# A change to a kernel

A Trainium2 kernel in raw Bass. Each change is traced through the code before it is run; then its result is given, and at the end why.

## The inputs

From the reference program:

~~~python
D_MODEL = 1024
BATCH = 1
SEQ = 256
DEPTH = 1
DEC_BATCH = 8
DEC_SEQ = 8
PAST_LEN = 2048
PAGE_SIZE = 128
D_MIX = D_MODEL
CONV_W = D_MIX // 2
CONV_GROUPS = 8
CONV_K = 3
LRU_W = D_MIX - CONV_W
LRU_HEADS = 8
LRU_HEAD_DIM = LRU_W // LRU_HEADS
LRU_CONV_K = 4
LRU_C = 8.0
N_EXPERTS = 32
TOP_K = 4
D_FF = D_MODEL
SWIGLU_LIMIT = 7.0
SWIGLU_ALPHA = 1.702
MOE_BLOCK = 128
LN_EPS = 1e-5
RMS_EPS = 1e-6
DEEPNORM_ALPHA = (2.0 * DEPTH) ** 0.25
DEEPNORM_BETA = (8.0 * DEPTH) ** -0.25
IN_COLS = 3 * CONV_W + 2 * LRU_W
kernel_name = "hybrid_conv_rglru_moe_decoder_step"
~~~

The reference program's inputs, by name, type and shape:

~~~text
x_prompt: float32 [1, 256, 1024]
x_sample: float32 [8, 8, 1024]
state_conv_a: float32 [1, 8, 2, 512]
state_conv_b: float32 [1, 8, 3, 512]
state_lru_h: float32 [1, 8, 512]
w_in: float32 [1, 1024, 2560]
conv_a_w: float32 [1, 3, 512]
conv_b_w: float32 [1, 4, 512]
conv_b_b: float32 [1, 512]
lru_wa: float32 [1, 8, 64, 64]
lru_ba: float32 [1, 512]
lru_wi: float32 [1, 8, 64, 64]
lru_bi: float32 [1, 512]
lru_lambda: float32 [1, 512]
gn_a: float32 [1, 512]
gn_b: float32 [1, 512]
w_out: float32 [1, 1024, 1024]
ln1_g: float32 [1, 1024]
ln1_b: float32 [1, 1024]
router_w: float32 [1, 1024, 32]
router_b: float32 [1, 32]
exp_w_gate: float32 [1, 32, 1024, 1024]
exp_b_gate: float32 [1, 32, 1024]
exp_w_up: float32 [1, 32, 1024, 1024]
exp_b_up: float32 [1, 32, 1024]
exp_w_down: float32 [1, 32, 1024, 1024]
exp_b_down: float32 [1, 32, 1024]
ln2_g: float32 [1, 1024]
ln2_b: float32 [1, 1024]
~~~

## The kernel

This version passes the check below. Parts that the changes do not touch are left out, as marked.

~~~python
import math
from contextlib import ExitStack
import concourse.bass as bass
from concourse import mybir
P = 128
D = 1024
CH = D // P
SEQ = 256
NB, DS = 8, 8
T = SEQ + NB * DS
TILES = [(0, 128), (128, 128), (256, 64)]
CW = 512
# ... lines 13 to 18 left out
NE, TOPK = 32, 4
UT = 64
MAXU = NE + T * TOPK // UT
TABW = MAXU + 2
HALF = D // 2
SLOTW = 4 * D
# ... lines 25 to 32 left out
OUT_PA, OUT_PB, OUT_PH, OUT_SA, OUT_SB, OUT_SH, OUTS = 0, 2, 5, 6, 22, 46, 54
IN_GROUPS = [(3, 3), (4, 4), (2, 5), (0, 3), (1, 4)]
# ... lines 35 to 42 stand in the diff
    i32, u32 = mybir.dt.int32, mybir.dt.uint32
    ALU, ACT, AX = mybir.AluOpType, mybir.ActivationFunctionType, mybir.AxisListType
    with ExitStack() as ctx:
        def sb(name, shape, dt=fp32):
            return ctx.enter_context(nc.sbuf_tensor(name, shape, dt))
        def sem(name):
            return ctx.enter_context(nc.semaphore(name))
        ring = sb("ring", [P, NSLOT, SLOTW])
        x = sb("x", [P, 3, D])
        xT = sb("xT", [P, CH, T])
        ident = sb("ident", [P, P])
# ... lines 54 to 63 stand in the diff
        unit_base = sb("unit_base", [P, TABW])
        unit_steps = sb("unit_steps", [P, T // UT - 1])
        iota_s = sb("iota_s", [P, UT])
        part_1 = sb("part_1", [P, 1])
        router_w = sb("router_w", [P, CH, NE])
        router_b = sb("router_b", [P, NE])
        ln_g = sb("ln_g", [P, D])
        ln_b = sb("ln_b", [P, D])
        stats = sb("stats", [P, 3, 12])
        mean_var = sb("mean_var", [P, 3, 2])
        rstd = sb("rstd", [P, 3])
        shift = sb("shift", [P, 3])
        unit_expert = sb("unit_expert", [1, TABW], i32)
        units_through = sb("units_through", [1, NE], i32)
        last_unit = sb("last_unit", [1, 1], i32)
        AREA = 15600
        area = sb("area", [P, AREA])
        at = [0]
        def carve(parts, *dims):
            n = math.prod(dims)
            v = area[0:parts, at[0]:at[0] + n]
            at[0] += n
            assert at[0] <= AREA, at[0]
            return v if len(dims) == 1 else v.rearrange("p (a b) -> p a b", b=dims[1])
# ... lines 88 to 93 left out
        gate_c = carve(P, CT, T)
        gl = carve(P, CT, T)
# ... lines 96 to 108 left out
        mixT = sb("mixT", [P, CH, T])
        at[0] = 0
        total = carve(P, 3, D)
        logit_part = carve(P, 3, P)
        logits = carve(P, 3, NE)
        top_v = carve(P, 3, 8)
        top_i = carve(P, 3, 8)
        top_f = carve(P, 3, TOPK)
        gates = carve(P, 3, TOPK)
        gsum = carve(P, 6)
        onehot = carve(P, 3, TOPK * NE)
        chosen_f = carve(P, 3, NE)
        more = carve(P, NE, T // UT - 1)
        n_more = carve(P, NE)
        ends = carve(P, NE + 1)
# ... lines 124 to 130 stand in the diff
        ended = carve(P, NE)
        expert_col = carve(P, 1)
        x_rows = carve(P, HALF)
        xTu = carve(P, HALF)
        hTu = carve(P, HALF)
        g_min = carve(P, HALF)
        up_clip = carve(P, HALF)
# ... lines 138 to 144 stand in the diff
            "first_cols params_in gatew_in router_in ln1_in ln2_in "
            "ident_ok four_ok consts_ok pads_ok bd_zero hist_ok "
            "xt_psum xt_dve chan_psum chan_ok lam_abs lam_exp lam_w lam_ln lam_ok "
            "proj_done xl_ok gl_ok c_ok bank_dve plain_ok xc_ok gates_psum sig_ok gelu_in gelu_t ath_ok one_m mult_ok "
            "x_scaled h_ok sqb_ok rmsb_psum rmsb_in rmsb_ok yb_ok conv_ok gained_ok sqa_ok rmsa_psum rmsa_in rmsa_ok "
# ... lines 150 to 156 stand in the diff
            "gated_ok spread_psum spread_ok combined total_ok "
            "ln2_centred ln2_var ln2_rstd ln2_norm out_dma dve_step act_step pool_step").split()}
# ... lines 159 to 161 left out
        product_done = ["gate_done", "up_done", "y_done"]
# ... lines 163 to 166 left out
        biases = [a["exp_b_gate"][0], a["exp_b_up"][0], a["exp_b_down"][0]]
        def slot_src(s, e):
            m = experts[s // 2]
            rows = m[e, (s % 2) * HALF:(s % 2 + 1) * HALF, :] if isinstance(e, int) else \
                m[bass.ds(e, 1), (s % 2) * HALF:(s % 2 + 1) * HALF, :].rearrange("o k n -> (o k) n")
            return rows.rearrange("(c p) n -> p c n", p=P)
        def slot(s):
            return ring[:, s, :].rearrange("p (c n) -> p c n", n=D)
        def sample_cols(v_, j):
            w_ = v_[:, j, S0:OW]
            return bass.AP(tensor=w_.tensor, offset=w_.offset, ap=[w_.ap[0], (SEG, NB), (1, DS)])
        @block.sync
        def _(sp):
            for t, (t0, n) in enumerate(TILES):
                src = a["x_prompt"][0, t0:t0 + n, :] if t < 2 else a["x_sample"].rearrange("b s d -> (b s) d")
                sp.dma_start(x[0:n, t, :], src).then_inc(x_in[t], 16)
            for i, (g, s) in enumerate(IN_GROUPS[:3]):
                first_col = g * CW
                if i == 0:
                    first_col += 2 * P
                    sp.dma_start(ring[:, s, :].rearrange("p (c n) -> p c n", n=CW)[:, :, 0:2 * P],
                                 w_in_v[:, :, g * CW:first_col]).then_inc(S["first_cols"], 16)
                if i == 1:
                    sp.wait_ge(S["params_in"], 16 * 11)
                sp.dma_start(ring[:, s, :].rearrange("p (c n) -> p c n", n=CW)[:, :, first_col - g * CW:CW],
                             w_in_v[:, :, first_col:(g + 1) * CW]).then_inc(slot_loaded[s], 16)
            for s in range(3):
                sp.dma_start(slot(s), slot_src(s, 0)).then_inc(slot_loaded[s], 16)
            for i, (g, s) in enumerate(IN_GROUPS[3:]):
                sp.wait_ge(S["proj_done"], CT * (i + 1))
                sp.dma_start(ring[:, s, :].rearrange("p (c n) -> p c n", n=CW),
                             w_in_v[:, :, g * CW:(g + 1) * CW]).then_inc(slot_loaded[s], 16)
            sp.wait_ge(S["proj_done"], 3 * CT)
            sp.dma_start(slot(5), w_out_v[:, CT:CH, :]).then_inc(slot_loaded[5], 16)
            sp.wait_ge(S["proj_done"], 4 * CT)
            sp.dma_start(slot(3), w_out_v[:, 0:CT, :]).then_inc(slot_loaded[3], 16)
            for s, done, count in ((4, "proj_done", 5 * CT), (5, "lru_psum", 3), (3, "out_psum", 3)):
                sp.wait_ge(S[done], count)
# ... lines 205 to 210 stand in the diff
            sp.wait_ge(S["tab_ok"], 1)
            def expert_load(e, before):
                used = sp.value_load(units_through[0:1, before], min_val=1, max_val=MAXU)
                for s in range(NSLOT):
                    sp.wait_ge(half_used[s // 2] if s % 2 == 0 else S[product_done[s // 2]], used)
                    sp.dma_start(slot(s), slot_src(s, e)).then_inc(slot_loaded[s], 16)
            expert_load(1, slice(0, 1))
            with sp.Fori(2, NE) as e:
                expert_load(e, bass.ds(e - 1, 1))
            for t in (1, 0, 2):
                t0, n = TILES[t]
                sp.wait_ge(ln2_ok[t], 1)
                dst = a["y_prompt"][0, t0:t0 + n, :] if t < 2 else a["y_sample"].rearrange("b s d -> (b s) d")
                sp.dma_start(dst, total[0:n, t, :]).then_inc(S["out_dma"], 16)
            sp.wait_ge(S["out_dma"], 48)
            sp.wait_ge(S["states_dma"], 96)
        @block.gpsimd
        def _(pool):
            g = nc.gpsimd
            step = [0]
            def settle(ins):
                step[0] += 1
                ins.then_inc(S["pool_step"], 1)
                pool.wait_ge(S["pool_step"], step[0])
            settle(g.memset(ident[:, :], 0.0))
            g.affine_select(out=ident[:, :], in_=ident[:, :], compare_op=ALU.not_equal, fill=1.0, base=0,
                            pattern=[[-1, P]], channel_multiplier=1).then_inc(S["ident_ok"], 1)
            g.memset(ones[:, :], 1.0).then_inc(S["consts_ok"], 1)
            settle(g.memset(ones_bf[:, :], 1.0))
# ... lines 240 to 245 stand in the diff
                            base=UT - 1, pattern=[[-1, P]], channel_multiplier=UT).then_inc(S["consts_ok"], 1)
            settle(g.iota(iota_i[:, :], pattern=[[1, P]], base=0, channel_multiplier=0))
            g.tensor_copy(iota_e[:, :], iota_i[:, 0:NE]).then_inc(S["consts_ok"], 1)
            g.tensor_copy(iota_s[:, :], iota_i[:, 0:UT]).then_inc(S["consts_ok"], 1)
            g.tensor_scalar(unit_steps[:, :], iota_i[:, 1:T // UT], UT, None, ALU.mult).then_inc(S["consts_ok"], 1)
            g.memset(bias_parts[:, :, :], 0.0).then_inc(S["parts_zero"], 1)
            g.memset(zero_col[:, :], 0.0)
            g.memset(part_sel[:, :], 0.0).then_inc(S["parts_zero"], 1)
            pool.wait_ge(S["parts_zero"], 2)
            pool.wait_ge(S["consts_ok"], 6)
            for i, p in enumerate((0, 32, 64)):
                g.tensor_copy(part_sel[p:p + 2, :], half_sel[:, :]).then_inc(S["sel_ok"], 1)
                pool.wait_ge(S["sel_ok"], i + 1)
            settle(g.iota(iota_i[:, 0:TABW], pattern=[[UT, TABW]], base=1, channel_multiplier=0))
            settle(g.tensor_copy(unit_base[:, :], iota_i[:, 0:TABW]))
# ... lines 261 to 263 left out
            samples = slice(S0, FW)
# ... lines 265 to 272 left out
            def put(col, n, src):
                return g.tensor_copy(states[:, :, col:col + n], src)
            def put_samples(j, col, n, src, first_col):
                return g.tensor_copy(
                    states[:, j, col:col + n * NB].rearrange("p (b k) -> p b k", k=n),
                    src.rearrange("p (b s) -> p b s", s=SEG)[:, :, first_col:first_col + n])
# ... lines 279 to 295 left out
            def bias_load(e, m, s):
                src = biases[m][e, :].rearrange("(h n) -> h n", h=2) if isinstance(e, int) else \
                    biases[m][bass.ds(e, 1), :].rearrange("o (h n) -> (o h) n", h=2)
                pool.dma_start(bias_rows[0:2, m, :], src).then_inc(S[s], 16)
            pool.wait_ge(S["states_dma"], 96)
            def load_gu(e):
                bias_load(e, 0, "gu_bias_in")
                bias_load(e, 1, "gu_bias_in")
            def split(count, next_expert=None):
                zero = zero_col[0:2, :].unsqueeze(2).to_broadcast([2, 2, HALF])
                zero_32 = zero_col[32:34, :].unsqueeze(2).to_broadcast([2, 2, HALF])
                whole, rest = bias_rows[0:2, 0:2, :], bias_rows[32:34, 0:2, :]
                g.tensor_tensor(bias_parts[0:2, :, :], whole, zero, ALU.add).then_inc(S["high_ok"], 1)
                pool.wait_ge(S["parts_zero"], 2)
                pool.wait_ge(S["high_ok"], count)
                g.tensor_tensor(rest, whole, bias_parts[0:2, :, :], ALU.subtract).then_inc(S["rest_ok"], 1)
                pool.wait_ge(S["parts_zero"], 2)
                pool.wait_ge(S["rest_ok"], count)
                if next_expert is not None:
                    load_gu(next_expert)
                g.tensor_tensor(bias_parts[32:34, :, :], rest, zero_32, ALU.add).then_inc(S["mid_ok"], 1)
                pool.wait_ge(S["parts_zero"], 2)
                pool.wait_ge(S["mid_ok"], count)
# ... lines 319 to 325 stand in the diff
            n_unit = pool.value_load(units_through[0:1, NE - 1:NE], min_val=NE, max_val=MAXU)
            e = pool.value_load(unit_expert[0:1, 1:2], min_val=0, max_val=NE - 1)
# ... lines 328 to 346 stand in the diff
            g.tensor_tensor(total[:, 0, :], total[:, 0, :], ln_b[:, :], ALU.add).then_inc(ln2_ok[0], 1)
        @block.scalar
        def _(act):
            s_ = nc.scalar
            step = [0]
            def settle(ins):
                step[0] += 1
                ins.then_inc(S["act_step"], 1)
                act.wait_ge(S["act_step"], step[0])
# ... lines 356 to 366 left out
            for dst, name in ((wa_bd, "lru_wa"), (wi_bd, "lru_wi")):
                for odd in range(2):
                    act.dma_start(dst[64 * odd:64 * odd + 64, :, 64 * odd:64 * odd + 64],
# ... lines 370 to 379 left out
            s_.activation(small[:, 1, :], small[:, 0, :], ACT.Exp, scale=-1.0).then_inc(S["lam_exp"], 1)
            act.wait_ge(S["lam_w"], 1)
            s_.activation(small[:, 3, :], small[:, 2, :], ACT.Ln).then_inc(S["lam_ln"], 1)
            for j in range(CT):
                act.wait_ge(S["proj_done"], j + 1)
                s_.copy(xl_pad[:, j, HIST:S0], bank[j][:, 0:SEQ])
                s_.copy(xl_pad[:, j, S0:FW].rearrange("p (b s) -> p b s", s=SEG)[:, :, HIST:SEG],
                        bank[j][:, SEQ:T].rearrange("p (b s) -> p b s", s=DS)).then_inc(S["xl_ok"], 1)
            for j in range(CT):
                act.wait_ge(S["proj_done"], CT + j + 1)
                s_.copy(gl[:, j, :], bank[j][:, 0:T]).then_inc(S["gl_ok"], 1)
# ... lines 391 to 395 left out
            for j in range(CT):
                act.wait_ge(S["proj_done"], 2 * CT + j + 1)
                s_.copy(gate_c[:, j, :], bank[j][:, 0:T]).then_inc(S["c_ok"], 1)
                gate_sigmoids(j)
            act.wait_ge(S["gelu_in"], 1)
            s_.activation(tmp[:, :, 0:T], tmp[:, :, 0:T], ACT.Tanh, scale=GELU_B).then_inc(S["gelu_t"], 1)
# ... lines 402 to 408 left out
            s_.activation(mult, mult, ACT.Sqrt).then_inc(S["mult_ok"], 1)
# ... lines 410 to 417 left out
            for j in range(CT):
                act.wait_ge(S["conv_ok"], j + 1)
                s_.mul(conv_gained[:, j, :], conv_a[:, j, :], chan[:, j, ROW_GA:ROW_GA + 1])\
                    .then_inc(S["gained_ok"], 1)
            act.wait_ge(S["rmsb_in"], 1)
            s_.activation(rms[:, 0:2], rms[:, 0:2], ACT.Sqrt)
            s_.activation(rms[0:UT, 2:3], rms[0:UT, 2:3], ACT.Sqrt).then_inc(S["rmsb_ok"], 1)
            act.wait_ge(S["plain_ok"], CT)
            s_.activation(tmp[:, :, 0:T], plain_a[:, :, 0:T], ACT.Square).then_inc(S["sqa_ok"], 1)
            act.wait_ge(S["rmsa_in"], 1)
            s_.activation(rms[:, 3:5], rms[:, 3:5], ACT.Sqrt)
            s_.activation(rms[0:UT, 5:6], rms[0:UT, 5:6], ACT.Sqrt).then_inc(S["rmsa_ok"], 1)
            act.wait_ge(S["states_psum"], 1)
            s_.copy(states_out, bank[6][0:OUTS, :]).then_inc(S["states_sb"], 1)
            act.wait_ge(S["states_sb"], 1)
            for name, col, n in (("prompt_conv_a", OUT_PA, 2), ("prompt_conv_b", OUT_PB, 3),
# ... lines 434 to 436 left out
                dst = a[name][0]
                if "conv" in name:
                    dst = dst.rearrange("b k c -> (b k) c")
                act.dma_start(dst, states_out[col:col + n, :]).then_inc(S["states_dma"], 16)
            def x1t(t):
                act.wait_ge(S["x1t_psum"], t + 1)
                if t < 2:
                    for h_ in range(2):
                        last = s_.copy(xT[:, 4 * h_:4 * h_ + 4, t * P:(t + 1) * P],
                                       bank[((2, 3), (4, 5))[t][h_]][:, :].rearrange("p (c n) -> p c n", c=4))
                else:
                    last = s_.copy(xT[:, :, 2 * P:T], bank[0][:, :].rearrange("p (c n) -> p c n", c=CH))
                last.then_inc(S["x1t_act"], 1)
# ... lines 450 to 456 stand in the diff
                if t == 0:
                    act.wait_ge(S["shift_ok"], 1)
                    s_.activation(x[:, 0, :], x[:, 0, :], ACT.Identity, bias=shift[:, 0:1],
# ... lines 460 to 465 left out
            x1t(2)
# ... lines 467 to 492 stand in the diff
                s_.copy(y_rows, bank[2][:, :]).then_inc(S["y_ok"], 1)
            for t, (t0, n) in enumerate(TILES):
                act.wait_ge(S["ln2_var"], t + 1)
                s_.activation(rstd[0:n, t:t + 1], rstd[0:n, t:t + 1], ACT.Sqrt).then_inc(S["ln2_rstd"], 1)
                if t == 0:
                    act.wait_ge(S["shift_ok"], 2)
                    s_.activation(total[:, 0, :], total[:, 0, :], ACT.Identity, bias=shift[:, 0:1],
                                  scale=rstd[:, 0:1]).then_inc(S["ln2_norm"], 1)
        @block.vector
        def _(dve):
            v = nc.vector
            step = [0]
            def settle(ins):
                step[0] += 1
                ins.then_inc(S["dve_step"], 1)
                dve.wait_ge(S["dve_step"], step[0])
# ... lines 509 to 515 left out
            v.reduce_sum(four_ident[:, :], ident[:, :].rearrange("p (j e) -> p e j", e=NE), AX.X)\
                .then_inc(S["four_ok"], 1)
            for t in range(3):
                dve.wait_ge(S["xt_psum"], t + 1)
                if t < 2:
                    for h_ in range(2):
                        last = v.tensor_copy(xT[:, 4 * h_:4 * h_ + 4, t * P:(t + 1) * P],
                                             bank[2 * t + h_][:, :].rearrange("p (c n) -> p c n", c=4))
                else:
                    last = v.tensor_copy(xT[:, :, 2 * P:T], bank[4][:, :].rearrange("p (c n) -> p c n", c=CH))
# ... lines 526 to 604 left out
            v.tensor_tensor(sq, mixT[:, CT:CH, :], mixT[:, CT:CH, :], ALU.mult).then_inc(S["sqb_ok"], 1)
# ... lines 606 to 629 left out
            def inv_rms_in(col, s):
# ... lines 631 to 634 left out
                v.reciprocal(rms[0:UT, col + 2:col + 3], rms[0:UT, col + 2:col + 3]).then_inc(S[s], 1)
# ... lines 636 to 641 left out
            def add_product(t, banks, col, s):
                n = TILES[t][1]
                for h_ in range(2):
                    src = banks[h_][0:n, :] if t < 2 else banks[h_][UT * h_:UT * h_ + UT, :]
# ... lines 646 to 658 left out
            def moments(src, t, n, s):
                v.bn_stats(stats[0:n, t, 0:6], src[0:n, t, 0:512])
                settle(v.bn_stats(stats[0:n, t, 6:12], src[0:n, t, 512:1024]))
# ... lines 662 to 667 left out
            def affine(dst, t, n, centred, count, root, s):
                v.scalar_tensor_tensor(dst[0:n, t, :], dst[0:n, t, :], mean_var[0:n, t, 0:1], ln_g[0:n, :],
                                       ALU.subtract, ALU.mult).then_inc(S[centred], 1)
                dve.wait_ge(S[centred], count)
                dve.wait_ge(S[root], t + 1)
                v.scalar_tensor_tensor(dst[0:n, t, :], dst[0:n, t, :], rstd[0:n, t:t + 1], ln_b[0:n, :],
                                       ALU.mult, ALU.add).then_inc(s, 1)
            dve.wait_ge(S["ln1_in"], 32)
            def residual(t):
                n = TILES[t][1]
                dve.wait_ge(S["out_psum"], t + 1)
                dve.wait_ge(S["lru_left"], t + 1)
                add_product(t, [bank[i] for i in CONV_BANKS[t]], 3, "resid_ok")
# ... lines 681 to 687 stand in the diff
                v.tensor_scalar(gsum[0:n, t:t + 1], top_v[0:n, t, 0:1], -1.0, None, ALU.mult).then_inc(S["top_ok"], 1)
                settle(v.max_index(top_i[0:n, t, :].bitcast(u32), top_v[0:n, t, :], logits[0:n, t, :]))
                settle(v.tensor_copy(top_f[0:n, t, :], top_i[0:n, t, 0:TOPK].bitcast(u32)))
                hot = onehot[0:n, t, :].rearrange("p (k e) -> p k e", e=NE)
                settle(v.tensor_tensor(hot, iota_e[0:n, :].unsqueeze(1).to_broadcast([n, TOPK, NE]),
                                       top_f[0:n, t, :].unsqueeze(2).to_broadcast([n, TOPK, NE]), ALU.is_equal))
# ... lines 694 to 709 stand in the diff
            affine(x, 1, P, "centred_ok", 1, "rstd_ok", x1_ok[1])
            residual(2)
            affine(x, 2, UT, "centred_ok", 2, "rstd_ok", x1_ok[2])
# ... lines 713 to 718 left out
            settle(v.tensor_tensor(more, counts.unsqueeze(2).to_broadcast([P, NE, T // UT - 1]),
                                   unit_steps[:, :].unsqueeze(1).to_broadcast([P, NE, T // UT - 1]), ALU.is_gt))
            settle(v.reduce_sum(n_more, more, AX.X))
            settle(v.tensor_tensor_scan(ends[:, 1:NE + 1], n_more, ones[:, 0:NE], 0.0, ALU.add, ALU.add))
            v.tensor_copy(units_through[:, :], ends[0:1, 1:NE + 1])
            v.tensor_scalar(last_unit[:, :], ends[0:1, NE:NE + 1], -1.0, None, ALU.add)
            v.tensor_scalar(ended, ends[:, 1:NE + 1], part_1[:, 0:1], None, ALU.is_lt)
            settle(v.scalar_tensor_tensor(pos, ends[:, 0:NE].unsqueeze(1).to_broadcast([P, 3, NE]), float(UT),
                                          bank[6][:, 0:3 * NE].rearrange("p (t e) -> p t e", e=NE),
# ... lines 728 to 745 stand in the diff
            settle(v.tensor_tensor(picks, onehot.rearrange("p t (k e) -> p t k e", e=NE),
# ... lines 747 to 758 stand in the diff
                for i, t in enumerate(order):
                    n = TILES[t][1]
                    dve.wait_ge(S["combined"], u * 3 + (i + 1))
                    for h_ in range(2):
                        b = bank[SUM_BANKS[t][h_]]
                        src = b[0:n, :] if t < 2 else b[UT * h_:UT * h_ + UT, :]
                        cols = slice(h_ * HALF, (h_ + 1) * HALF)
                        last = v.tensor_tensor(total[0:n, t, cols], src, total[0:n, t, cols], ALU.add)
                    last.then_inc(S["total_ok"], 1)
                    if then:
                        dve.wait_ge(S["total_ok"], u * 3 + (i + 1))
                        then(t)
            def unit(u, next_expert, next_unit):
# ... lines 772 to 778 stand in the diff
                v.tensor_scalar(up_clip, bank[1][:, :], LIMIT, -LIMIT, ALU.min, ALU.max).then_inc(S["up_free"], 1)
                dve.wait_ge(S["up_free"], u + 1)
                dve.wait_ge(S["glu_ok"], u + 1)
# ... lines 782 to 793 stand in the diff
                moments(total, t, TILES[t][1], "ln2_var")
                if t == 0:
                    dve.wait_ge(S["ln2_rstd"], 1)
# ... lines 797 to 803 stand in the diff
            pe.wait_ge(S["ident_ok"], 1)
            for t, (t0, n) in enumerate(TILES):
                pe.wait_ge(x_in[t], 16)
                for c in range(CH):
                    b, col = (2 * t + c // 4, (c % 4) * P) if t < 2 else (4, c * n)
                    last = nc.tensor.transpose(bank[b][:, col:col + n], x[0:n, t, c * P:(c + 1) * P],
                                               ident[0:n, 0:n])
                last.then_inc(S["xt_psum"], 1)
            pe.wait_ge(S["xt_dve"], 3)
            def by_channel():
                pe.wait_ge(S["params_in"], 16 * 11)
                for j in range(CT):
                    last = nc.tensor.transpose(bank[6][:, j * 64:j * 64 + ROWS], params[:, j * P:(j + 1) * P],
                                               ident[0:ROWS, 0:ROWS])
                last.then_inc(S["chan_psum"], 1)
            def gate_products(j):
# ... lines 820 to 822 left out
                mm(bank[4][:, 0:OW], wa_bd[:, j, :], xc[:, j, :], start=True, stop=True)
                mm(bank[5][:, 0:OW], wi_bd[:, j, :], xc[:, j, :], start=True, stop=True)\
                    .then_inc(S["gates_psum"], 1)
            def sum_squares(col, ok, s):
                pe.wait_ge(S[ok], 1)
                for t, (t0, n) in enumerate(TILES):
                    for j in range(CT):
                        last = mm(bank[7][0:n, col + t:col + t + 1], tmp[:, j, t0:t0 + n], ones[:, 0:1],
# ... lines 831 to 834 left out
            for gi, (g, s) in enumerate(IN_GROUPS):
# ... lines 836 to 858 left out
            def out_product(t, banks, grp, s):
                t0, n = TILES[t]
# ... lines 861 to 878 left out
            for t in range(3):
                if t:
                    pe.wait_ge(S["lru_left"], (None, 1, 3)[t])
                out_product(t, CONV_BANKS[t], 0, 3).then_inc(S["out_psum"], 1)
                if t == 0:
                    pe.wait_ge(S["states_ok"], 1)
                    pe.wait_ge(S["lru_left"], 2)
                    for j in range(CT):
                        last = nc.tensor.transpose(bank[6][0:OUTS, j * P:(j + 1) * P], states[:, j, 0:OUTS],
                                                   ident[:, :])
# ... lines 889 to 891 left out
            def x1t(t):
                t0, n = TILES[t]
                pe.wait_ge(x1_ok[t], 1)
                for c in range(CH):
                    b, col = ((2, 4)[t] + c // 4, (c % 4) * P) if t < 2 else (0, c * n)
                    last = nc.tensor.transpose(bank[b][:, col:col + n], x[0:n, t, c * P:(c + 1) * P],
                                               ident[0:n, 0:n])
                last.then_inc(S["x1t_psum"], 1)
            def router(t):
                t0, n = TILES[t]
                pe.wait_ge(S["x1t_act"], t + 1)
                for c in range(CH):
                    j = c % 4
                    last = mm(bank[LOGIT_BANKS[t]][j * NE:(j + 1) * NE, 0:n], router_w[:, c, :], xT[:, c, t0:t0 + n],
# ... lines 906 to 914 stand in the diff
            x1t(1)
            logit_sum(0)
# ... lines 917 to 922 left out
            pe.wait_ge(S["chosen_ok"], 3)
            for t, (t0, n) in enumerate(TILES):
# ... lines 925 to 940 stand in the diff
            def transposed(b, src, s):
                for c in range(4):
# ... lines 943 to 954 stand in the diff
                for hf in range(2):
                    pe.wait_ge(slot_loaded[2 * m + hf], e * 16 + 16 * (PRIOR[2 * m + hf] + 1))
                    w = slot(2 * m + hf)
                    for c in range(4):
                        lhsT = left[:, c * P + hf * UT:c * P + hf * UT + UT]
# ... lines 960 to 975 stand in the diff
                for t in order:
                    t0, n = TILES[t]
                    for h_ in range(2):
                        b = bank[SUM_BANKS[t][h_]]
                        last = mm(b[0:n, :] if t < 2 else b[UT * h_:UT * h_ + UT, :],
# ... lines 981 to 1007 stand in the diff
                transposed(3, x_rows, "xu_psum")
# ... lines 1009 to 1018 stand in the diff
        "router_w", "router_b", "exp_w_gate", "exp_b_gate", "exp_w_up", "exp_b_up", "exp_w_down", "exp_b_down",
        "ln2_g", "ln2_b"]
_OUTS = [("y_prompt", (1, SEQ, D)), ("y_sample", (NB, DS, D)), ("prompt_conv_a", (1, 1, 2, CW)),
         ("prompt_conv_b", (1, 1, 3, CW)), ("prompt_lru_h", (1, 1, CW)), ("sample_conv_a", (1, NB, 2, CW)),
         ("sample_conv_b", (1, NB, 3, CW)), ("sample_lru_h", (1, NB, CW))]
def kernel(**inputs):
# ... lines 1025 to 1037 left out
    return tuple(r.results[0][f"out_{name}"] for name, _ in _OUTS)
~~~

## The check

Each version is built for the chip and then run in the instruction-level simulator with its race detector on. The run must end, and the outputs must be finite and agree with the reference within bounds. A version can fail by a data race, a semaphore race, a deadlock, NaN or inf, wrong values, a read of memory that it has not written, or a refusal by the build. The simulator fills memory that was never written with NaN and refuses most reads of bytes that still belong to an earlier tile.

## Change 1, to the kernel above

~~~diff
--- before.py
+++ after.py
@@ -35,8 +35,8 @@
 LRU_BANKS = [(4, 5), (6, 1), (0, 0)]
 CONV_BANKS = [(2, 3), (4, 5), (0, 0)]
 LOGIT_BANKS = [1, 7, 3]
-SUM_BANKS = [(5, 6), (7, 4), (1, 1)]
-SUM_ORDER = (0, 2, 1)
+SUM_BANKS = [(5, 6), (7, 4), (2, 2)]
+SUM_ORDER = (0, 1, 2)
 PRIOR = [0, 0, 0, 3, 2, 2]
 def hybrid_layer(nc, a):
     fp32, bf16 = mybir.dt.float32, mybir.dt.bfloat16
@@ -54,10 +54,12 @@
         ones = sb("ones", [P, P])
         ones_bf = sb("ones_bf", [P, P], bf16)
         earlier_bf = sb("earlier_bf", [P, P], bf16)
+        earlier_twice = sb("earlier_twice", [UT, 2, UT], bf16)
         four_ident = sb("four_ident", [P, NE])
         half_sel = sb("half_sel", [2, P])
         part_sel = sb("part_sel", [66, P], bf16)
         zero_col = sb("zero_col", [34, 2])
+        member = sb("member", [P, 3, UT], bf16)
         bias_parts = sb("bias_parts", [66, 2, HALF], bf16)
         iota_i = sb("iota_i", [P, P], i32)
         iota_e = sb("iota_e", [P, NE])
@@ -124,7 +126,7 @@
         pos = carve(P, 3, NE)
         place = carve(P, 3, NE)
         gate_of = carve(P, 3, NE)
-        member = carve(P, 3, UT)
+        first_member = carve(P, 3, UT)
         gated = carve(P, 3, P)
         spread = carve(P, T)
         picked = carve(P, 3, TOPK * NE)
@@ -138,7 +140,11 @@
         sig = carve(P, HALF)
         hid = carve(P, HALF)
         y_rows = carve(P, HALF)
-        bias_rows = carve(34, 3, HALF)
+        bias_rows = carve(34, 2, HALF)
+        parts_area = carve(P, 8 * HALF)
+        x_parts = parts_area.bitcast(bf16).rearrange("p (k n) -> p k n", n=D)
+        down_bias = mixT[0:NE, 0:4, 0:D // 4]
+        gates_T = mixT[0:NE, 5, :]
         chosen = sb("chosen", [P, 3, NE], bf16)
         bank = [ctx.enter_context(nc.psum_tensor(f"bank{i}", [P, 512], fp32)) for i in range(8)]
         S = {n: sem(n) for n in (
@@ -150,7 +156,8 @@
             "cv_ok states_ok states_psum states_sb states_dma "
             "lru_psum lru_left out_psum resid_ok centred_ok var_ok rstd_ok shift_ok norm_ok scaled_ok "
             "x1t_psum x1t_act part_psum part_ok logit_psum top_ok exp_ok chosen_ok rank_psum "
-            "expert_col_ok expert_psum tab_ok gu_bias_in gu_bias_used down_bias_in down_bias_used "
+            "expert_col_ok expert_psum tab_ok gu_bias_in gu_bias_used down_bias_in gates_T_psum gates_T_ok "
+            "hi_ok low_zero parts_ok "
             "parts_zero sel_ok high_ok rest_ok mid_ok gu_split "
             "gate_done gate_free up_done up_free sig_done glu_ok hid_ok "
             "member_ok gathered rows_ok xu_psum xu_ok hu_psum hu_ok y_done y_ok "
@@ -205,6 +212,9 @@
                 sp.dma_start(slot(s), slot_src(s, 0)).then_inc(slot_loaded[s], 16)
             for t in range(3):
                 sp.wait_ge(x1_ok[t], 1)
+            sp.wait_ge(S["out_psum"], 3)
+            sp.dma_start(down_bias, a["exp_b_down"][0].rearrange("e (a n) -> e a n", a=4))\
+                .then_inc(S["down_bias_in"], 16)
             for v, name in ((ln_g, "ln2_g"), (ln_b, "ln2_b")):
                 sp.dma_start(v[:, :], a[name].partition_broadcast(P).rearrange("p o n -> p (o n)"))\
                     .then_inc(S["ln2_in"], 16)
@@ -240,6 +250,7 @@
             g.affine_select(out=earlier_bf[:, :], in_=ones_bf[:, :], compare_op=ALU.is_gt, fill=0.0, base=0,
                             pattern=[[1, P]], channel_multiplier=-1).then_inc(S["consts_ok"], 1)
             pool.wait_ge(S["consts_ok"], 2)
+            g.tensor_copy(earlier_twice[:, :, :], earlier_bf[0:UT, 0:UT].unsqueeze(1).to_broadcast([UT, 2, UT]))
             settle(g.affine_select(out=half_sel[:, :], in_=ones[0:2, :], compare_op=ALU.is_ge, fill=0.0,
                                    base=0, pattern=[[1, P]], channel_multiplier=-UT))
             g.affine_select(out=half_sel[:, :], in_=half_sel[:, :], compare_op=ALU.is_ge, fill=0.0,
@@ -319,7 +330,6 @@
                 g.tensor_tensor(bias_parts[64:66, :, :], rest, bias_parts[32:34, :, :], ALU.subtract)\
                     .then_inc(S["gu_split"], 1)
             load_gu(0)
-            bias_load(0, 2, "down_bias_in")
             pool.wait_ge(S["gu_bias_in"], 32)
             split(1)
             pool.wait_ge(S["tab_ok"], 1)
@@ -328,19 +338,14 @@
             pool.wait_ge(S["gu_split"], 1)
             load_gu(e)
             with pool.Fori(0, n_unit) as u:
-                e_down = pool.value_load(unit_expert[0:1, bass.ds(u + 1, 1)], min_val=0, max_val=NE - 1)
                 e_gu = pool.value_load(unit_expert[0:1, bass.ds(u + 2, 1)], min_val=0, max_val=NE - 1)
                 gu_in, used, splits = pool.to_reg(u * 32 + 64), pool.to_reg(u + 1), pool.to_reg(u + 2)
                 pool.wait_ge(S["tab_ok"], 1)
                 pool.wait_ge(S["gu_bias_in"], gu_in)
                 pool.wait_ge(S["gu_bias_used"], used)
                 split(splits, e_gu)
-                pool.wait_ge(S["tab_ok"], 1)
-                pool.wait_ge(S["down_bias_used"], used)
-                bias_load(e_down, 2, "down_bias_in")
             pool.wait_ge(S["gu_split"], n_unit + 1)
             pool.wait_ge(S["gu_bias_in"], n_unit * 32 + 64)
-            pool.wait_ge(S["down_bias_in"], n_unit * 16 + 16)
             pool.wait_ge(S["ln2_in"], 32)
             pool.wait_ge(S["ln2_norm"], 1)
             settle(g.tensor_tensor(total[:, 0, :], total[:, 0, :], ln_g[:, :], ALU.mult))
@@ -450,7 +455,12 @@
             def logit_parts(t):
                 n = TILES[t][1]
                 act.wait_ge(S["part_psum"], t + 1)
-                s_.copy(logit_part[:, t, 0:n], bank[LOGIT_BANKS[t]][:, 0:n]).then_inc(S["part_ok"], 1)
+                if t < 2:
+                    s_.copy(logit_part[:, t, :], bank[LOGIT_BANKS[t]][:, 0:n]).then_inc(S["part_ok"], 1)
+                else:
+                    s_.copy(logit_part[:, t, :].rearrange("p (a n) -> p a n", n=UT),
+                            bank[LOGIT_BANKS[t]][:, 0:UT].unsqueeze(1).to_broadcast([P, 2, UT]))\
+                        .then_inc(S["part_ok"], 1)
             for t, (t0, n) in enumerate(TILES):
                 act.wait_ge(S["var_ok"], t + 1)
                 s_.activation(rstd[0:n, t:t + 1], rstd[0:n, t:t + 1], ACT.Sqrt).then_inc(S["rstd_ok"], 1)
@@ -467,26 +477,31 @@
             logit_parts(2)
             for t, (t0, n) in enumerate(TILES):
                 act.wait_ge(S["top_ok"], t + 1)
-                s_.activation(gates[0:n, t, :], top_v[0:n, t, 0:TOPK], ACT.Exp, bias=gsum[0:n, t:t + 1],
-                              accum_out=gsum[0:n, 3 + t:4 + t]).then_inc(S["exp_ok"], 1)
+                s_.activation(gates[:, t, :], top_v[:, t, 0:TOPK], ACT.Exp, bias=gsum[:, t:t + 1],
+                              accum_out=gsum[:, 3 + t:4 + t]).then_inc(S["exp_ok"], 1)
             for t, (t0, n) in enumerate(TILES):
                 act.wait_ge(x1_ok[t], 1)
                 s_.mul(total[0:n, t, :], x[0:n, t, :], ALPHA).then_inc(S["scaled_ok"], 1)
+            act.wait_ge(S["states_dma"], 96)
+            for t, (t0, n) in enumerate(TILES):
+                s_.copy(x_parts[0:n, 3 * t, :], x[0:n, t, :]).then_inc(S["hi_ok"], 1)
             act.wait_ge(S["gathered"], 1)
             s_.copy(x_rows, bank[3][:, :]).then_inc(S["rows_ok"], 1)
             act.wait_ge(S["xu_psum"], 1)
             s_.copy(xTu, bank[3][:, :]).then_inc(S["xu_ok"], 1)
+            act.wait_ge(S["gates_T_psum"], 1)
+            s_.copy(gates_T, bank[5][0:NE, 0:T]).then_inc(S["gates_T_ok"], 1)
             act.wait_ge(S["tab_ok"], 1)
             n_unit = act.value_load(units_through[0:1, NE - 1:NE], min_val=NE, max_val=MAXU)
             with act.Fori(0, n_unit) as u:
                 act.wait_ge(S["gate_free"], u + 2)
                 s_.activation(sig, g_min, ACT.Sigmoid, scale=SWISH).then_inc(S["sig_done"], 1)
-                act.wait_ge(S["spread_psum"], u + 1)
-                s_.copy(spread, bank[5][:, 0:T]).then_inc(S["spread_ok"], 1)
                 act.wait_ge(S["gathered"], u + 2)
                 s_.copy(x_rows, bank[3][:, :]).then_inc(S["rows_ok"], 1)
                 act.wait_ge(S["hu_psum"], u + 1)
                 s_.copy(hTu, bank[4][:, :]).then_inc(S["hu_ok"], 1)
+                act.wait_ge(S["spread_psum"], u + 1)
+                s_.copy(spread, bank[5][:, 0:T]).then_inc(S["spread_ok"], 1)
                 act.wait_ge(S["xu_psum"], u + 2)
                 s_.copy(xTu, bank[3][:, :]).then_inc(S["xu_ok"], 1)
                 act.wait_ge(S["y_done"], u + 1)
@@ -681,7 +696,7 @@
                 dve.wait_ge(S["resid_ok"], t + 1)
                 moments(x, t, n, "var_ok")
             def best_experts(t):
-                n = TILES[t][1]
+                n = P
                 dve.wait_ge(S["logit_psum"], t + 1)
                 settle(v.tensor_tensor(logits[0:n, t, :], bank[LOGIT_BANKS[t]][0:n, 0:NE], router_b[0:n, :], ALU.add))
                 settle(v.max(top_v[0:n, t, :], logits[0:n, t, :]))
@@ -694,16 +709,13 @@
                 settle(v.reduce_sum(chosen_f[0:n, t, :], hot.rearrange("p k e -> p e k"), AX.X))
                 v.tensor_copy(chosen[0:n, t, :], chosen_f[0:n, t, :]).then_inc(S["chosen_ok"], 1)
             def normed_gates(t):
-                n = TILES[t][1]
+                n = P
                 dve.wait_ge(S["exp_ok"], t + 1)
                 settle(v.reciprocal(gsum[0:n, 3 + t:4 + t], gsum[0:n, 3 + t:4 + t]))
                 settle(v.tensor_scalar(gates[0:n, t, :], gates[0:n, t, :], gsum[0:n, 3 + t:4 + t], None, ALU.mult))
             residual(0)
             dve.wait_ge(S["states_ok"], 1)
-            v.memset(ends[:, 0:1], 0.0)
-            v.memset(gates[UT:P, 2, :], 0.0)
-            v.memset(chosen_f[UT:P, 2, :], 0.0)
-            settle(v.memset(onehot[UT:P, 2, :], 0.0))
+            settle(v.memset(ends[:, 0:1], 0.0))
             dve.wait_ge(S["rstd_ok"], 1)
             offset(0)
             residual(1)
@@ -728,18 +740,18 @@
                                           ALU.mult, ALU.add))
             v.reduce_sum(expert_col, ended, AX.X).then_inc(S["expert_col_ok"], 1)
             settle(v.scalar_tensor_tensor(place, pos, 1.0, chosen_f, ALU.add, ALU.mult))
-            def members(e, u):
+            def members(dst, e, u):
                 for t in range(3):
-                    last = v.tensor_scalar(member[:, t, :], iota_s[:, :], unit_base[:, u], place[:, t, e],
+                    last = v.tensor_scalar(dst[:, t, :], iota_s[:, :], unit_base[:, u], place[:, t, e],
                                            ALU.add, ALU.is_equal)
                 last.then_inc(S["member_ok"], 1)
-            def gated_members(e):
+            def gated_members(src, e):
                 for t in range(3):
                     last = v.tensor_scalar(gated[:, t, :].rearrange("p (h s) -> p h s", h=2),
-                                           member[:, t, :].unsqueeze(1).to_broadcast([P, 2, UT]),
+                                           src[:, t, :].unsqueeze(1).to_broadcast([P, 2, UT]),
                                            gate_of[:, t, e], None, ALU.mult)
                 last.then_inc(S["gated_ok"], 1)
-            members(slice(0, 1), slice(0, 1))
+            members(first_member, slice(0, 1), slice(0, 1))
             for t in range(3):
                 normed_gates(t)
             picks = picked.rearrange("p t (k e) -> p t k e", e=NE)
@@ -747,12 +759,26 @@
                                    gates.unsqueeze(3).to_broadcast([P, 3, TOPK, NE]), ALU.mult))
             settle(v.reduce_sum(gate_of, picks.rearrange("p t k e -> p t e k"), AX.X))
             dve.wait_ge(S["member_ok"], 1)
-            gated_members(slice(0, 1))
+            gated_members(first_member, slice(0, 1))
             dve.wait_ge(S["expert_psum"], 1)
             v.tensor_scalar(unit_expert[:, :], bank[7][0:1, 0:TABW], float(NE - 1), None, ALU.min)\
                 .then_inc(S["tab_ok"], 1)
             dve.wait_ge(S["tab_ok"], 1)
             dve.wait_ge(S["scaled_ok"], 3)
+            dve.wait_ge(S["gathered"], 1)
+            v.memset(x_parts[UT:P, 7, :], 0.0).then_inc(S["low_zero"], 1)
+            for t in range(2):
+                dve.wait_ge(S["hi_ok"], t + 1)
+                settle(v.tensor_tensor(x[:, t, :], x[:, t, :], x_parts[:, 3 * t, :], ALU.subtract))
+                settle(v.tensor_copy(x_parts[:, 3 * t + 1, :], x[:, t, :]))
+                v.tensor_tensor(x_parts[:, 3 * t + 2, :], x[:, t, :], x_parts[:, 3 * t + 1, :], ALU.subtract)\
+                    .then_inc(S["parts_ok"], 1)
+            dve.wait_ge(S["hi_ok"], 3)
+            settle(v.tensor_tensor(x[0:UT, 2, :], x[0:UT, 2, :], x_parts[0:UT, 6, :], ALU.subtract))
+            settle(v.tensor_copy(x_parts[0:UT, 7, :], x[0:UT, 2, :]))
+            settle(v.tensor_copy(x_parts[UT:P, 6, :], x_parts[0:UT, 7, :]))
+            v.tensor_tensor(x_parts[0:UT, 7, :], x[0:UT, 2, :], x_parts[0:UT, 7, :], ALU.subtract)\
+                .then_inc(S["parts_ok"], 1)
             dve.sem_inc(S["gate_free"], 1)
             n_last = dve.value_load(last_unit[0:1, 0:1], min_val=NE - 1, max_val=MAXU - 1)
             def add_results(u, order, then=None):
@@ -772,7 +798,7 @@
                 dve.wait_ge(S["gate_done"], u + 1)
                 v.tensor_scalar(g_min, bank[0][:, :], LIMIT, None, ALU.min).then_inc(S["gate_free"], 1)
                 dve.wait_ge(S["gated_ok"], u + 1)
-                members(next_expert, next_unit)
+                members(member, next_expert, next_unit)
                 dve.wait_ge(S["sig_done"], u + 1)
                 v.tensor_tensor(g_min, g_min, sig, ALU.mult).then_inc(S["glu_ok"], 1)
                 dve.wait_ge(S["up_done"], u + 1)
@@ -782,12 +808,13 @@
                 v.scalar_tensor_tensor(hid, up_clip, 1.0, g_min, ALU.add, ALU.mult).then_inc(S["hid_ok"], 1)
                 dve.wait_ge(S["spread_psum"], u + 1)
                 dve.wait_ge(S["member_ok"], u + 2)
-                gated_members(next_expert)
+                gated_members(member, next_expert)
+            add_results(0, SUM_ORDER)
             second = dve.value_load(unit_expert[0:1, 1:2], min_val=0, max_val=NE - 1)
             unit(0, bass.ds(second, 1), slice(1, 2))
             with dve.Fori(0, n_last) as before:
                 e = dve.value_load(unit_expert[0:1, bass.ds(before + 2, 1)], min_val=0, max_val=NE - 1)
-                add_results(before, SUM_ORDER)
+                add_results(before + 1, SUM_ORDER)
                 unit(before + 1, bass.ds(e, 1), bass.ds(before + 2, 1))
             dve.wait_ge(S["ln2_in"], 32)
             def second_norm(t):
@@ -797,7 +824,7 @@
                     offset(0)
                 else:
                     affine(total, t, TILES[t][1], "ln2_centred", t, "ln2_rstd", ln2_ok[t])
-            add_results(n_last, (0, 1, 2), then=second_norm)
+            add_results(n_last + 1, (0, 1, 2), then=second_norm)
         @block.tensor
         def _(pe):
             mm = nc.tensor.matmul
@@ -906,9 +933,8 @@
                               start=c < 4, stop=c >= 4, tile_position=(0, j * NE), skip_group_check=True)
                 last.then_inc(S["part_psum"], 1)
             def logit_sum(t):
-                n = TILES[t][1]
                 pe.wait_ge(S["part_ok"], t + 1)
-                mm(bank[LOGIT_BANKS[t]][0:n, 0:NE], logit_part[:, t, 0:n], four_ident[:, :], start=True, stop=True)\
+                mm(bank[LOGIT_BANKS[t]][:, 0:NE], logit_part[:, t, :], four_ident[:, :], start=True, stop=True)\
                     .then_inc(S["logit_psum"], 1)
             x1t(0)
             router(0)
@@ -925,16 +951,24 @@
                 for t2 in range(t):
                     mm(bank[6][:, t * NE:(t + 1) * NE], ones_bf[:, :], chosen[:, t2, :],
                        start=t2 == 0, stop=False)
-                mm(bank[6][:, t * NE:(t + 1) * NE], earlier_bf[0:n, :], chosen[0:n, t, :],
+                before_it = earlier_bf[:, :] if t < 2 else earlier_twice[:, :, :].rearrange("p a n -> p (a n)")
+                mm(bank[6][:, t * NE:(t + 1) * NE], before_it, chosen[0:n, t, :],
                    start=t == 0, stop=True)
             for t, (t0, n) in enumerate(TILES):
                 last = mm(bank[6][:, 3 * NE:4 * NE], ones_bf[0:n, :], chosen[0:n, t, :],
                           start=t == 0, stop=t == 2)
             last.then_inc(S["rank_psum"], 1)
             def gather():
+                for k in range(8):
+                    for side in range(2):
+                        last = mm(bank[3][side * UT:(side + 1) * UT, :], member[:, k // 3, :],
+                                  x_parts[:, k, side * HALF:(side + 1) * HALF], start=k == 0, stop=k == 7,
+                                  skip_group_check=True)
+                last.then_inc(S["gathered"], 1)
+            def first_gather():
                 for t, (t0, n) in enumerate(TILES):
                     for side in range(2):
-                        last = mm(bank[3][side * UT:(side + 1) * UT, :], member[0:n, t, :],
+                        last = mm(bank[3][side * UT:(side + 1) * UT, :], first_member[0:n, t, :],
                                   x[0:n, t, side * HALF:(side + 1) * HALF], start=t == 0, stop=t == 2,
                                   skip_group_check=True)
                 last.then_inc(S["gathered"], 1)
@@ -943,12 +977,16 @@
                     last = nc.tensor.transpose(bank[b][:, c * P:(c + 1) * P], src[:, c * P:(c + 1) * P], ident[:, :])
                 last.then_inc(S[s], 1)
             pe.wait_ge(S["member_ok"], 1)
-            gather()
+            first_gather()
             pe.wait_ge(S["expert_col_ok"], 1)
             mm(bank[7][0:1, 0:TABW], expert_col[0:TABW, :], ident[0:TABW, 0:TABW], start=True, stop=True)\
                 .then_inc(S["expert_psum"], 1)
             pe.wait_ge(S["rows_ok"], 1)
             transposed(3, x_rows, "xu_psum")
+            pe.wait_ge(S["gated_ok"], 1)
+            for t, (t0, n) in enumerate(TILES):
+                last = nc.tensor.transpose(bank[5][0:NE, t0:t0 + n], gate_of[0:n, t, :], ident[0:n, 0:n])
+            last.then_inc(S["gates_T_psum"], 1)
             pe.wait_ge(S["tab_ok"], 1)
             n_last = pe.value_load(last_unit[0:1, 0:1], min_val=NE - 1, max_val=MAXU - 1)
             def product(b, m, left, s, e, between=None):
@@ -960,16 +998,28 @@
                         end = hf == 1 and c == 3
                         for side in range(2):
                             last = mm(bank[b][side * UT:(side + 1) * UT, :], lhsT,
-                                      w[:, c, side * HALF:(side + 1) * HALF], start=False, stop=end,
-                                      skip_group_check=True)
+                                      w[:, c, side * HALF:(side + 1) * HALF],
+                                      start=m == 2 and hf == 0 and c == 0, stop=end, skip_group_check=True)
                     if hf == 0:
                         last.then_inc(half_used[m], 1)
                         if between:
                             between()
                 last.then_inc(S[s], 1)
             def biased(b, m):
-                sel, rows = (part_sel, bias_parts[:, m, :]) if m < 2 else (half_sel, bias_rows[0:2, m, :])
-                return mm(bank[b][:, :], sel[:, :], rows, start=True, stop=False, skip_group_check=True)
+                for side in range(2):
+                    last = mm(bank[b][side * UT:(side + 1) * UT, :], part_sel[:, side * UT:(side + 1) * UT],
+                              bias_parts[:, m, :], start=True, stop=False, skip_group_check=True)
+                return last
+            def gated_biases():
+                pe.wait_ge(S["down_bias_in"], 16)
+                pe.wait_ge(S["gates_T_ok"], 1)
+                for t in SUM_ORDER:
+                    t0, n = TILES[t]
+                    for h_ in range(2):
+                        b = bank[SUM_BANKS[t][h_]]
+                        last = mm(b[0:n, :] if t < 2 else b[UT * h_:UT * h_ + UT, :], gates_T[:, t0:t0 + n],
+                                  down_bias[:, 2 * h_:2 * h_ + 2, :], start=True, stop=True, skip_group_check=True)
+                    last.then_inc(S["combined"], 1)
             def combine(u, order):
                 pe.wait_ge(S["spread_ok"], u + 1)
                 pe.wait_ge(S["y_ok"], u + 1)
@@ -981,27 +1031,23 @@
                                   spread[UT * h_:UT * h_ + UT, t0:t0 + n], y_rows[UT * h_:UT * h_ + UT, :],
                                   start=True, stop=True, skip_group_check=True)
                     last.then_inc(S["combined"], 1)
-            def unit(u, e, before=None):
+            def unit(u, e, results):
                 pe.wait_ge(S["xu_ok"], u + 1)
                 pe.wait_ge(S["gu_split"], u + 1)
                 pe.wait_ge(S["gate_free"], u + 1)
                 biased(0, 0)
-                product(0, 0, xTu, "gate_done", e,
-                        between=None if before is None else lambda: combine(before, SUM_ORDER))
-                if before is not None:
-                    pe.wait_ge(S["total_ok"], before * 3 + 2)
+                product(0, 0, xTu, "gate_done", e, between=results)
                 biased(1, 1).then_inc(S["gu_bias_used"], 1)
                 product(1, 1, xTu, "up_done", e)
-                if before is not None:
-                    pe.wait_ge(S["total_ok"], before * 3 + 3)
+                pe.wait_ge(S["parts_ok"], 3)
+                pe.wait_ge(S["low_zero"], 1)
+                pe.wait_ge(S["member_ok"], u + 2)
+                gather()
+                pe.wait_ge(S["total_ok"], u * 3 + 3)
                 pe.wait_ge(S["gated_ok"], u + 1)
                 for t, (t0, n) in enumerate(TILES):
                     last = nc.tensor.transpose(bank[5][:, t0:t0 + n], gated[0:n, t, :], ident[0:n, 0:n])
                 last.then_inc(S["spread_psum"], 1)
-                pe.wait_ge(S["member_ok"], u + 2)
-                gather()
-                pe.wait_ge(S["down_bias_in"], u * 16 + 16)
-                biased(2, 2).then_inc(S["down_bias_used"], 1)
                 pe.wait_ge(S["hid_ok"], u + 1)
                 transposed(4, hid, "hu_psum")
                 pe.wait_ge(S["rows_ok"], u + 2)
@@ -1009,10 +1055,10 @@
                 pe.wait_ge(S["hu_ok"], u + 1)
                 product(2, 2, hTu, "y_done", e)
             pe.wait_ge(S["sel_ok"], 3)
-            unit(0, 0)
+            unit(0, 0, gated_biases)
             with pe.Fori(0, n_last) as before:
                 e = pe.value_load(unit_expert[0:1, bass.ds(before + 1, 1)], min_val=0, max_val=NE - 1)
-                unit(before + 1, e, before)
+                unit(before + 1, e, lambda: combine(before, SUM_ORDER))
             combine(n_last, (0, 1, 2))
 _INS = ["x_prompt", "x_sample", "state_conv_a", "state_conv_b", "state_lru_h", "w_in", "conv_a_w", "conv_b_w",
         "conv_b_b", "lru_wa", "lru_ba", "lru_wi", "lru_bi", "lru_lambda", "gn_a", "gn_b", "w_out", "ln1_g", "ln1_b",
~~~

### Trace

1. The diff in order.
 - SUM_BANKS tile 2 moves from bank 1 to bank 2; SUM_ORDER becomes (0, 1, 2).
 - New SBUF: `earlier_twice` and `member` (bf16). The carved member becomes `first_member`.
 - `bias_rows` shrinks; `parts_area`/`x_parts` is added; `down_bias` and `gates_T` alias `mixT`.
 - Semaphores: `down_bias_used` goes; gates_T_psum, gates_T_ok, hi_ok, low_zero, parts_ok arrive.
 - SP loads all down biases once. Pool writes `earlier_twice` and drops its per-unit down load.
 - ACT: tile 2 logits doubled, Exp over 128 rows, high parts, `gates_T`, spread copy moved later.
 - DVE: tile 2 over 128 rows, three memsets gone, x split in place, add_results renumbered.
 - PE: doubled ranks, 8-step bf16 gather, gates transpose, per-side biases, `gated_biases`, `unit` reordered.

2. Space in the area, in fp32 columns. Through `ends`: 3072+384+96+24+24+12+12+6+384+96+128+32+33 = 4303. pos, place, gate_of 288, first_member 192, gated 384, spread 320, picked 384 give 5871. ended and expert_col give 5904. Eight HALF buffers give 10000, bias_rows 1024 gives 11024, parts_area 4096 gives 15120. That is under 15600. In bf16 `x_parts` holds 8192 elements, 8 slots of 1024.

3. SBUF total. The printed tensors: ring 98304, x 12288, xT 10240 make 120832. The constants from ident to iota_e make 5768 (256 and 384 of them new): 126600. unit_base to ln_b add 9836, the small ones 540: 136976. area 62400, mixT 10240, chosen 192: 209808 bytes, against about 208 KiB. Growth is 640 bytes. Any tensor declared in the omitted lines cannot be added; the visible total leaves about 3,000 bytes before padding.

4. Are rows 64..127 of tile 2 real data now that the memsets are gone? router(2) writes bank 3 columns 0:64 on all 128 partitions. ACT writes `logit_part[:, 2, :]` as two copies of them. `logit_sum` gives row p+64 the logits of token p. `best_experts` with n = P fills logits, top_v, gsum, onehot, chosen_f and chosen; Exp and `normed_gates` fill gates. Nothing is left unwritten.

5. Ranks. For t = 2 the stationary operand is [64, 128], twice `earlier_bf[0:UT, 0:UT]`, against `chosen[0:64, 2]`. Rows p and p+64 get the same rank, on top of tiles 0 and 1. Counts still use `chosen[0:n]`, so nothing is counted twice. `place` matches in both halves.

6. `earlier_twice` has no increment. It reads `earlier_bf` after `consts_ok` 2, which needs both earlier increments. It is same-partition work, and the next Pool instruction is a settled one. The Trainium skill gives each Q7 core FIFO order, and completion needs all cores, so later `consts_ok` increments (iota_e is the fourth) follow it. DVE needs iota_e before `chosen_ok`, and PE waits `chosen_ok` 3. The wait itself lies in omitted lines.

7. The split. Slot 3t is the rounded x, x becomes the residual, 3t+1 the rounded residual, 3t+2 the rest. For tile 2: rows 0:64 of slot 7 take the middle part, are copied to `x_parts[UT:P, 6, :]`, then are overwritten by the rest; each step but the last is settled. Rows 64:128 of slot 7 are zero. With k // 3, gather pairs 0..2 with tile 0, 3..5 with tile 1, 6..7 with tile 2: hi·m + mid·m, then low·m + 0. The sum is x to roughly fp32 precision, since member is 0 or 1. The partition-shifted copy starts at 0 and 64, and has one input.

8. Is x overwritten while read? DVE waits `scaled_ok` 3 (ACT multiply), `gathered` 1 (first_gather, the last PE read) and `hi_ok` t+1. All readers are done. PE waits `parts_ok` 3 and `low_zero` before gather.

9. Does x_parts hit old area data? ACT waits `states_dma` 96 before its copies, so states_out is out. The DVE memset has no such wait, but it covers partitions 64:128 and states_out uses only OUTS = 54 rows. ACT's older work is behind `exp_ok` 3. Other old carves are in omitted lines.

10. mixT aliases. SP waits `out_psum` 3, the last matmul reading mixT, before loading chunks 0..3. ACT writes chunk 5 after `gates_T_psum`, later on PE still. PE waits `down_bias_in` 16 and `gates_T_ok` 1. The operands are [32, n] and [32, 2, 256] to [n, 512]: 512 columns, one bank. A builder that insisted on equal rank would object; nothing printed shows such a rule.

11. Bank 5 for gates_T: PE waits `gated_ok` 1, so gate_of is settled. x1t(1)'s data in banks 4 and 5 was copied before `x1t_act`, which router awaited. Bank 6 was read by DVE before `member_ok`. Bank 7 was read before `tab_ok`.

12. Counts. gated_biases gives combined 1..3; `add_results(0, ...)` waits 1, 2, 3 and gives total_ok 1..3; unit(0) waits `u * 3 + 3` = 3. In unit(1), combine(0) gives 4..6, add_results(1) matches, wait 6. For unit 10: 31..33, wait 33. The final combine(n_last) pairs with add_results(n_last + 1). SUM_ORDER is the same on both engines.

13. The `total_ok` wait before `biased(1, 1)` is gone. Can bias 1 overwrite bank 1 under up_clip's read? In unit u, PE waits `hid_ok` u+1, and DVE issues hid only after `up_free` u+1. The read has finished before unit u+1 starts.

14. Bank 2 carries y and tile 2's sums. combine(u) waits `y_ok` u+1, after ACT's read. The y product of unit u+1 comes after `total_ok` 3(u+1)+3, after DVE's read. Bank 4: combine waits hu_ok through the preceding product; the hid transposes come after total_ok. Bank 5: combine waits spread_ok; the gated transposes come after total_ok. Bank 3: `xu_ok` u+1 precedes gather, `rows_ok` u+2 precedes the transposes.

15. Start flags. Each product side occupies its own 64 partitions, two quadrants, so a start on one side leaves the other's bits. `biased` starts each side; for m == 2 only hf 0, c 0 starts. The gather starts at k == 0 per side.

16. Member reuse. DVE rewrites `member` in unit u+1 after `gate_done` u+2, which PE raises after gather of unit u; MATMULs complete in order. `gated_ok` u+1 covers DVE's own reader. first_member is written once.

17. Is there a cycle in the new order? PE in unit 0: gate with biases, up, gather, total_ok 3, spread, hid_ok 1. DVE: add_results(0) needs only combined 1..3, then gate_done, members, sig_done, up_done, hid, then spread_psum. ACT: sig, gathered 2, hu_psum, spread, xu_psum, y_done. PE needs rows_ok 2 before xu and hu_ok 1 before y; both come earlier on ACT. spread_ok is needed only in the next combine. No cycle.

18. Pool: the down-bias waits and loads go together. The two remaining loads per unit give gu_in = 32u + 64, and the final wait is unchanged. The bias term now enters as gates · b_down once per token, which equals its former share in y_rows.

19. No fault was found. The riskiest access is combine and the y product sharing bank 2, closed by `pe.wait_ge(S["total_ok"], u * 3 + 3)` and the `y_ok` wait. Residual risk lies in the omitted area carves, the SBUF margin and the three-dimensional moving operand. The forecast is a pass.

Verdict before the run: it passes the check (chance of passing: 82 in 100).

### Result

The version passed the check. It also gave the right result on a Trainium2 chip.

## Why change 1 passed

A near version failed with a data race:

~~~text
RaceCondition: Single-core race (core 0)
WRITE(area) without proper synchronization with prior op READ(area) that updates states_dma to 16, but this WRITE only waited on states_dma >= 0. The prior op is SDMA packets on HWDGE queue of Activation (qActDynamicHW) engines 0,1 (#19 on engine 0).
Prior Instruction I-439 : ACT DMACopy wait:S[states_sb]>=1 out=[dt.float32@out_prompt_conv_a_set:[[512, 2], [1, 512]]] in=[dt.float32@area_set+14310:[[15600, 2], [1, 512]]] queue=qActDynamicHW mode=Copy oob_is_err=True cce_op=AluOpType.bypass single_packet=False ant_dge_precooked=True  update:S[states_dma]+=16
[cut]
~~~

From that version to this one:

~~~diff
--- before.py
+++ after.py
@@ -483,4 +483,5 @@
                 act.wait_ge(x1_ok[t], 1)
                 s_.mul(total[0:n, t, :], x[0:n, t, :], ALPHA).then_inc(S["scaled_ok"], 1)
+            act.wait_ge(S["states_dma"], 96)
             for t, (t0, n) in enumerate(TILES):
                 s_.copy(x_parts[0:n, 3 * t, :], x[0:n, t, :]).then_inc(S["hi_ok"], 1)
~~~

`parts_area` begins at fp32 column 11024 of `area` and ends at 15120, so slot k of `x_parts` starts at 11024 + 512k. Slot 6 is 14096 to 14608 and slot 7 is 14608 to 15120. The near version's message puts the state output rows at 14310, 512 wide, to 14822. Rows 0:OUTS (54) of slots 6 and 7 therefore cover bytes that ACT's output DMAs still read.

`act.wait_ge(S["states_dma"], 96)` keeps this right. The six DMAs add 16 each, so 96 means that all have ended before any high-part copy. DVE's writes to rows 0:UT of those slots come after `dve.wait_ge(S["hi_ok"], 3)` and inherit the order. Its early memset touches only partitions UT:P.

Without the line, the message reports a WRITE(area) that "only waited on states_dma >= 0" against the DMA for `out_prompt_conv_a`. The cut message does not name the writer. It is likely the third copy of the loop, into slot 6, since slots 0 and 3 end before 14310. ACT's queue order does not help: a DMA is issued there but runs on the DMA engines. The rule comes from the message and from the Trainium skill's DMA page: only the full semaphore count shows that the DMA is done.

The trace in hindsight. The forecast was right. Step 9 decided it: it named `states_dma` 96 for ACT's copies and the 54-row limit for DVE's memset. It did not place `states_out`; the message's 14310 shows the overlap with slots 6 and 7. Step 19 called the bank 2 sharing the riskiest access, while the near run broke at the wait of step 9. One count is off: step 16 places the rewrite of `member` in unit u+1 but names `gated_ok` u+1, while the code waits there for u+2, which unit u's `gated_members` raises; its conclusion holds. Steps 3, 6 and 9 rested in part on left-out lines, and step 10 on the builder taking a three-dimensional moving operand. The pass settles the SBUF margin, the remaining old carves and that operand.

To carry over. When a new buffer is carved over an area that earlier output DMAs read, work out both column and partition ranges. Then check that each overlapping compute write is ordered behind the full DMA count, since issue on the same engine's queue does not order it.
